# A change to a kernel

A Trainium2 kernel in raw Bass. Each change is traced through the code before it is run; then its result is given, and at the end why.

## The inputs

From the reference program:

~~~python
D_MODEL = 1024
BATCH = 1
SEQ = 256
DEPTH = 1
CHUNK = 64
Q_BLOCK = 128
MEM_LEN = 256
EPS = 1e-6
MLA_HEADS = 4
MLA_Q_RANK = 256
MLA_KV_RANK = 128
MLA_NOPE = 64
MLA_ROPE = 32
MLA_V = 128
ROPE_THETA = 10000.0
FOX_HEADS = 4
FOX_DIM = 64
CHK_HEADS = 4
CHK_DIM = 64
CHK_LEFT = 8
BAND = (CHK_LEFT + 1) * CHUNK
REL_MAX = 128
REL_SIZE = (CHUNK - 1) + REL_MAX + 1
A_WIDTH = MLA_HEADS * MLA_V
B_WIDTH = FOX_HEADS * FOX_DIM
C_WIDTH = CHK_HEADS * CHK_DIM
MIX_WIDTH = A_WIDTH + B_WIDTH + C_WIDTH
IN_SIZES = (MLA_Q_RANK, MLA_KV_RANK, MLA_ROPE,
            B_WIDTH, B_WIDTH, B_WIDTH, FOX_HEADS,
            C_WIDTH, C_WIDTH, C_WIDTH)
IN_WIDTH = sum(IN_SIZES)
IN_SPLIT_POINTS = tuple(int(v) for v in np.cumsum(IN_SIZES)[:-1])
CROSS_HEADS = 4
CROSS_DIM = 128
CROSS_WIDTH = CROSS_HEADS * CROSS_DIM
FFN_HIDDEN = ((-(-(8 * D_MODEL) // 3) + 255) // 256) * 256
DEPTH_2 = 2
N_EVEN = (DEPTH_2 + 1) // 2
N_ODD = DEPTH_2 // 2
GM_GROUPS = 4
GM_CH = D_MODEL // 8
def setup_inputs(seed=0):
    out = dict(first_inputs(seed))
    for name, value in second_inputs(seed + 1).items():
        if name != "x":
            out[name + "_2"] = value
    return out
def setup_inputs(seed=0):
    import zlib
    import numpy as np
    out = dict(_drawn_inputs(seed))
    spreads = {}
    factors = {'norm_cross': 8.0,
     'norm_mem': 6.01,
     'norm_mix_2': 5.898,
     'norm_ffn_2': 38.6,
     'ev_g_v_2': 41.723,
     'ev_b_s_2': 30.842,
     'ev_pool_scale_2': 22.169,
     'od_lam_q1_2': 64.0,
     'od_lam_k1_2': 64.0,
     'od_lam_q2_2': 131.375,
     'od_lam_k2_2': 7.397,
     'od_g_sub_2': 200.0,
     'final_norm_2': 22.5,
     'norm_ffn': 5.046}
    for name, (base, spread) in spreads.items():
        noise = np.random.default_rng([zlib.crc32(name.encode()), seed]).standard_normal(out[name].shape)
        drawn = base * np.exp(spread * noise) if base else spread * noise
        out[name] = jnp.asarray(drawn.astype(out[name].dtype))
    for name, factor in factors.items():
        out[name] = (out[name] * factor).astype(out[name].dtype)
    return out
~~~

## The kernel

This version passes the check below. Parts that the changes do not touch are left out, as marked.

~~~python
from contextlib import ExitStack
import numpy as np
import concourse.bass as bass
from concourse import mybir
P = 128
D = 1024
KT = D // P
T = 256
NB = T // P
EPS = 1e-6
NEG = -1e30
MLA_H, NOPE, ROPE, MLA_V = 4, 64, 32, 128
QK = NOPE + ROPE
FFN = 2816
FT = FFN // P
HEADS8, TOPK, NKEYS = 8, 16, 128
# ... lines 17 to 31 left out
SLOT = 4096
# ... lines 33 to 38 left out
CHOICE_TILES, GATE_TILES = 14, 12
# ... lines 40 to 43 left out
FILLERS = {("y", 0): 11, ("cross", 1): 8, ("ffn", 1): 8, ("mix_0", 0): 18, ("peer_0", 1): 10, ("sub", 0): 18, ("peer_1", 1): 10,
           "mix_1": 20, ("gu", 0): 6, ("probs", 0): 6, ("probs", 6): 6, ("probs", 8): 9, ("values", 4): 5, ("values", 6): 5, ("values", 15): 5}
COLS = {}
_at = 0
for _name, _n in (("norm_mix", 8), ("q_norm", 2), ("kv_norm", 1), ("out_norm", 8), ("norm_cross", 8),
                  ("norm_mem", 8), ("norm_ffn", 8), ("final_norm", 8), ("ada_b", 96),
                  ("norm_mix_2", 16), ("norm_ffn_2", 16), ("g_v", 4), ("pool_scale", 4), ("b_s", 4),
                  ("g_sub", 1), ("final_norm_2", 8), ("f_bias", 4)):
    COLS[_name] = (_at, _n)
    _at += _n
NCOLS = _at
def _plan():
    order = [("win", i) for i in range(5)] + [("mla",), ("ck",), ("cv",), ("wo", 0), ("wo", 1), ("wcq",), ("wco",)]
    order += [("gu", i) for i in range(FT // 2)] + [("down", i) for i in range(6)]
    order += [("ev", 0), ("ev", 1), ("ev", 2), ("evs",), ("evo", 0), ("evo", 1)] + [("pq", 0, i) for i in range(4)]
    order += [("od", i) for i in range(6)] + [("odo", 0), ("odo", 1)] + [("pq", 1, i) for i in range(4)]
# ... lines 60 to 66 stand in the diff
BLOCKS_A = 59
BUFFER = [b % 3 if b < BLOCKS_A else (b - BLOCKS_A) % 7 for b in range(ADA_BLOCKS)]
assert sum(BLOCKS_BEHIND.values()) == ADA_BLOCKS
SIZE = {("mla",): 2 * 384 + 768, ("evs",): 1024, ("down", 5): 2048}
SIZE |= {("win", i): KT * (WIN[i + 1] - WIN[i]) for i in range(5)}
# ... lines 72 to 77 left out
def program(nc, d, out):
    ctx = ExitStack()
    with ctx:
        def sb(name, n, dt=F32):
            return ctx.enter_context(nc.sbuf_tensor(name, [P, n], dt))
        sems = {}
        def sem(name):
            if name not in sems:
                sems[name] = ctx.enter_context(nc.semaphore(name))
            return sems[name]
        shared = (("HN", NB * D), ("HT", KT * T), ("ring", SLOTS * SLOT),
                  ("arena", T * NKEYS))
        with ExitStack() as whole_floats:
            hn_flat, ht_flat, ring, arena = [whole_floats.enter_context(nc.sbuf_tensor(name, [P, n], F32))[:, :] for name, n in shared]
        hn_r, ht_r, ring_r = [sb(f"{name}_rounded", n, F32R)[:, :] for name, n in shared[:3]]
# ... lines 93 to 100 stand in the diff
        cols = sb("cols", NCOLS)
        ident = sb("ident", P)[:, :]
        iota = sb("iota", P)[:, :]
        MOD = sb("MOD", 96)
        vec = sb("vec", 64)
        stat = sb("stat", 3 * 80)
        small = sb("small", 64)
        slots_t = sb("slots_t", 3 * T)[:, :].rearrange("p (a t) -> p a t", a=3)
        pos_i = sb("pos_i", NB, I32)
        ps = ctx.enter_context(nc.psum_tensor("ps", [P, 8, 512], F32))
        def col(name, i=0, n=None):
            a, w = COLS[name]
            return cols[:, a + i:a + i + (w if n is None else n)]
        class Region:
            def __init__(self, at=0):
                self.at = at
            def take(self, n, dt=None):
                a = arena[:, self.at:self.at + n]
                self.at += n
                assert self.at <= T * NKEYS, self.at
                return a if dt is None else a.bitcast(dt)
        def bc(a, n):
            return a.unsqueeze(2).to_broadcast([a.shape[0], a.shape[1], n])
        def r3(a, n):
            return a.rearrange("p (a b) -> p a b", a=n)
        w_high = r3(parts_r[:, 0:2 * SLOT], 2)
        ht_parts = [r3(parts_r[:, i * KT * T:(i + 1) * KT * T], KT) for i in (4, 5)]
        split_no = {name: i for i, name in enumerate(IN_PARTS)}
        one = Region()
        causal = r3(one.take(2 * T), NB)
        chunked = r3(one.take(2 * T), NB)
        tri = r3(one.take(2 * T), NB)
        rot = r3(one.take(2 * ROPE), NB)
        relb = one.take(2 * 4 * T).rearrange("p (b h k) -> p b h k", b=2, h=4)
        start_reuse = one.at
        pa = r3(one.take(2 * 416), NB)
        fqk = r3(one.take(4 * T), 4)
        pc = r3(one.take(2 * 260), NB)
        cqk = r3(one.take(4 * T), 4)
        pe_ = r3(one.take(2 * 256), NB)
        lat_n = r3(one.take(2 * 384), NB)
        lat_t = r3(one.take(3 * T), 3)
        mq = r3(one.take(2 * 384), NB)
        mq_t = r3(one.take(4 * T), 4)
        mkv = r3(one.take(2 * 768), NB)
# ... lines 146 to 157 stand in the diff
        ada_block = [arena[:, ada_at + i * D:ada_at + (i + 1) * D] for i in range(3)]
        c_row = arena[:, ada_at + 3 * D:ada_at + 4 * D]
        one.take(ada_at + 4 * D - one.at)
        cross_k = r3(one.take(4 * T), 4)
        cross_v = r3(one.take(2 * 512), NB)
        cross_q, cross_t = fqk, mq_t
        cross_o = r3(cqk.rearrange("p a b -> p (a b)"), NB)
        ffn = Region()
        ffn.take(2 * FT * T)
        act_high, act_low = [r3(act_parts_r[:, i * FT * T:(i + 1) * FT * T], FT) for i in range(2)]
        silu_g = r3(ffn.take(2 * 512), 2)
        diag_f = ffn.take(D)
        assert ffn.at <= parts_at
        x_rows = r3(arena[:, parts_at:parts_at + 2 * D], NB)
# ... lines 172 to 239 left out
        def norm(src, dst, segs, junk=None):
            return dict(src=src, dst=dst, segs=segs, junk=junk or dst)
        whole = [(0, D)]
        NORMS = {
# ... lines 244 to 258 left out
        at = 0
# ... lines 260 to 273 left out
        def unit_of(kind, b, g=0):
# ... lines 275 to 292 left out
            elif kind == "chk":
# ... lines 294 to 298 left out
                u["scale"], u["dv"], u["mask"] = 0.125, 64, "rel"
                u["out"] = ymix[:, b, 768:1024]
            elif kind == "cross":
                u["qk"] = [[(cross_q[:, h, b * P:(b + 1) * P], cross_k[:, h, :])] for h in range(4)]
                u["v"] = lambda kb, h: cross_v[:, kb, h * P:(h + 1) * P]
                u["scale"], u["dv"], u["mask"] = float(P) ** -0.5, 128, None
                u["out"] = cross_o[:, b, :]
            else:
# ... lines 307 to 311 left out
                u["scale"], u["dv"], u["mask"] = 0.125, 128, causal_3
# ... lines 313 to 321 left out
                sbuf, pbuf, ptbuf = (s_buf3, p_buf3, pt_buf3) if u["kind"] == "diff" else (s_buf, p_buf, pt_buf)
                u["s"], u["p"], u["pt"] = sbuf[:, n % 2], pbuf[:, n % 2], ptbuf[:, n % 2]
                n += 1
# ... lines 325 to 330 stand in the diff
        def weights_low(name):
# ... lines 332 to 338 stand in the diff
        def tile(name):
            return ps[:, tile_no[name] % 8, :]
# ... lines 341 to 360 left out
        act_l = r3(hn_r[:, 0:512], 2)
        act_h = r3(hn_r[:, 512:1024], 2)
# ... lines 363 to 373 left out
        def _(pe):
            def claim(name):
                i = len(tile_no)
                tile_no[name] = i
                if i >= 8:
                    pe.wait_ge(sem(f"drained{i % 8}"), i // 8)
                return ps[:, i % 8, :]
            def publish(ins, name):
                ins.then_inc(sem(f"filled{tile_no[name] % 8}"), 1)
                return sem(f"filled{tile_no[name] % 8}"), tile_no[name] // 8 + 1
            def in_parts(out_, w, x, first, last):
                for i, (p, q) in enumerate(((w[0], x[0]), (w[0], x[1]), (w[1], x[0]))):
                    mm = pe.matmul(out_, p, q, start=(first and i == 0), stop=(last and i == 2))
                return mm
# ... lines 388 to 397 stand in the diff
                        for k in range(KT):
# ... lines 399 to 414 stand in the diff
                    for k in range(nk):
                        if norm is not None and k % 4 == 0:
                            wait_drained(pe, (norm, b, k))
                        if ready is not None:
                            ready(b, k)
                        mm = pe.matmul(t[:, 0:n], src[:, k, b * P:(b + 1) * P], w[:, k, :],
                                       start=(k == 0), stop=(k == nk - 1))
                    released[chunk] = publish(mm, (name, b))
            def turned(chunk, name, src, w, n, norm=None):
                for i in range(n // 256):
                    t = claim((name, i))
                    for j in range(2):
                        for k in range(KT):
                            if norm is not None and i == j == k % 4 == 0:
                                for b in range(NB):
                                    wait_drained(pe, (norm, b, k))
                            mm = pe.matmul(t[:, j * T:(j + 1) * T], w[:, k, i * 256 + j * P:i * 256 + (j + 1) * P],
                                           src[:, k, :], start=(k == 0), stop=(k == KT - 1))
                    released[chunk] = publish(mm, (name, i))
            def fill(t, name):
                for _ in range(FILLERS.get(name, 0)):
                    pe.matmul(t[:, 0:P], ident, iota, start=True, stop=True)
            def turn(norm, nk=KT):
                n = NORMS[norm]
                for b in range(NB):
                    for i in range(0, nk, 4):
                        t = claim((norm, b, i))
# ... lines 442 to 463 left out
            def turn_probs(u):
                for half in range(2):
# ... lines 466 to 473 left out
                    publish(mm, ("pt", u["no"], half))
            def values(u):
                t = claim(("o", u["no"]))
# ... lines 477 to 482 left out
                publish(mm, ("o", u["no"]))
# ... lines 484 to 491 left out
            def spread(name, diag, n=8):
                pe.wait_ge(sem("diag"), SPREADS[name] + 1)
                for i in range(0, n, 4):
                    t = claim(("spread", name, i))
                    for k in range(i, i + 4):
                        mm = pe.matmul(t[:, (k - i) * P:(k - i + 1) * P], ones, diag[:, k * P:(k + 1) * P], start=True, stop=True)
                    publish(mm, ("spread", name, i))
            pe.wait_ge(sem("consts"), 48)
# ... lines 500 to 509 stand in the diff
                    turn("mem")
            wait_weights(pe, ("mla",))
            w = weights(("mla",))
            rows(("mla",), "mq", lat_t, r3(w[:, 0:768], 2), 384, 2, norm="lat")
            for half in range(2):
                for b in range(NB):
                    t = claim(("mkv", half, b))
# ... lines 517 to 529 stand in the diff
            pe.wait_ge(sem("masks"), 64)
            attention(ATT["self"])
            turn("y")
            for i in range(2):
                wait_weights(pe, ("wo", i))
                rows(("wo", i), ("wo", i), HT, r3(weights(("wo", i)), KT), 512, norm=None if i else "y")
            turn("cross")
            wait_weights(pe, ("wcq",))
            turned(("wcq",), "wcq", HT, r3(weights(("wcq",)), KT), 512, norm="cross")
            pe.wait_ge(sem("stored"), STORED["wcq"])
# ... lines 540 to 544 left out
            w = r3(weights(("wco",)), 4)
            for b in range(NB):
                for half in range(2):
                    t = claim(("wco", b, half))
                    for k in range(4):
                        mm = pe.matmul(t, cross_t[:, k, b * P:(b + 1) * P], w[:, k, half * 512:(half + 1) * 512],
                                       start=(k == 0), stop=(k == 3))
# ... lines 552 to 558 stand in the diff
                    spread("end1", diag_f)
                name = ("down", c)
                nk = 4 if c < 5 else 2
                w = parts(name, nk)
                pe.wait_ge(sem("act_ready"), (4 * c + nk) // 2)
                for k in range(nk):
                    kt = 4 * c + k
                    for b in range(NB):
                        for half in range(2):
                            mm = in_parts(down[2 * b + half], [a[:, kt, b * P:(b + 1) * P] for a in (act_high, act_low)],
                                          [p[:, k, half * 512:(half + 1) * 512] for p in w], kt == 0, kt == FT - 1)
                            if kt == FT - 1:
                                released[name] = publish(mm, ("down", b, half))
                if c < 5:
                    mm.then_inc(sem("down_read"), 1)
                    released[name] = (sem("down_read"), c + 1)
            def experts(l):
                turn(f"peer_{l}")
                def key_scores(h):
                    pe.wait_ge(sem("stored"), STORED[f"pq_{l}_{h}"])
                    t = claim((f"sc_{l}", h))
# ... lines 580 to 583 left out
                    publish(mm, (f"sc_{l}", h))
# ... lines 585 to 690 left out
            pe.wait_ge(sem("stored"), STORED["ev"])
# ... lines 692 to 718 left out
            wait_weights(pe, ("od", 0))
# ... lines 720 to 726 left out
            pe.wait_ge(sem("stored"), STORED["od"])
# ... lines 728 to 740 left out
        def _(act):
            own = [0]
            def step(ins):
                own[0] += 1
                ins.then_inc(sem("act_steps"), 1)
            def settle():
                act.wait_ge(sem("act_steps"), own[0])
            def root(name, x=None, arrived=None):
                n = NORMS[name]
                ns = len(n["segs"])
                for b in range(NB):
# ... lines 752 to 759 left out
                    for i, j, width in widths(n["segs"]):
                        ins = act.activation(rms[:, c + i:c + j], ss[:, c + i:c + j], ACT.Sqrt, bias=vec[:, 58:59] if name == "sub" else eps,
                                             scale=1.0 / width)
# ... lines 763 to 782 left out
            def stored(name):
# ... lines 784 to 786 left out
                act.sem_inc(sem("stored"), 1)
# ... lines 788 to 791 left out
            def high_part(name):
                n = split_no[name]
                wait_weights(act, name)
                if n >= 2:
                    s, v = released[IN_PARTS[n - 2]]
                    act.wait_ge(s, v)
                act.activation(weights_high(name), weights(name), ACT.Copy).then_inc(sem("weights_high"), 1)
# ... lines 799 to 817 left out
            act.wait_ge(sem("made"), 3)
            load_table(ACT.Sqrt)
            root("mix", arrived="x_loaded")
# ... lines 821 to 826 stand in the diff
            act.wait_ge(sem(f"drained{i % 8}"), i // 8 + 1)
# ... lines 828 to 847 stand in the diff
            step(act.activation(fz[:, 2], fz[:, 1], ACT.Exp))
            settle()
            act.activation(fz[:, 3], fz[:, 2], ACT.Ln, bias=unit).then_inc(sem("forget_ln"), 1)
            load_table(ACT.Exp)
            for name, dst in (("mq_t", mq_t), ("mk_t", mk_t)):
                for b in range(NB):
                    put(dst[0:QK, :, b * P:(b + 1) * P], (name, b, 0), src=lambda t: r3(t[0:QK, :], 4))
# ... lines 855 to 857 left out
            for b in range(NB):
                put(cross_v[:, b, :], ("cv", b))
            stored("cv")
# ... lines 861 to 867 left out
            high_part(("gu", 0))
            load_table(ACT.Exp)
            for i in range(2):
                put(cross_q[:, 2 * i:2 * i + 2].rearrange("p a t -> p (a t)"), ("wcq", i))
            stored("wcq")
            attention(ATT["cross"])
            load_table(ACT.Sqrt)
            for b in range(NB):
                put(cross_t[:, :, b * P:(b + 1) * P], ("cross_t", b, 0), src=lambda t: r3(t, 4))
# ... lines 877 to 879 left out
            high_part(("gu", 1))
            root("ffn", "wco")
            for i in range(FT // 2):
                if i >= 2:
                    act.wait_ge(sem("act_ready"), i - 1)
                put(silu_g[:, i % 2], (("gu", i), 0), ACT.Silu)
# ... lines 886 to 892 stand in the diff
            end, mix = NORMS["end1"]["col"], NORMS["mix_0"]["col"]
            for b in range(NB):
                act.wait_ge(sem("x_ready"), X_READY["down"] - NB + b + 1)
# ... lines 896 to 901 left out
                act.activation(HN[:, b, :], x_rows[:, b, :], ACT.Square, accum_out=ss[:, mix + b:mix + b + 1]).then_inc(sem("end_squares"), 1)
# ... lines 903 to 906 left out
            def sub_squares(b):
                act.wait_ge(sem("y_ready"), 2 + b)
                for i, (lo, hi) in enumerate(sub["segs"]):
                    c = sub["col"] + 8 * b + i
                    step(act.activation(HN[:, b, lo:hi], do[:, b, lo:hi], ACT.Square, accum_out=ss[:, c:c + 1]))
            def sub_root(b):
                c = slice(sub["col"] + 8 * b, sub["col"] + 8 * b + 8)
                settle()
                act.activation(rms[:, c], ss[:, c], ACT.Sqrt, bias=vec[:, 58:59], scale=1.0 / P).then_inc(sem("rooted"), 1)
            def experts(l):
# ... lines 917 to 929 left out
                def keep_scores(n):
                    act.wait_ge(sem("expert_scored"), l * TILES + n + 1)
                    dst = early[:, n] if n < CHOICE_TILES else meanwhile[:, n - CHOICE_TILES]
                    act.activation(dst, ps[:, 4 + n % 2, 0:T], ACT.Gelu).then_inc(sem("early_kept"), 1)
# ... lines 934 to 950 left out
                for n in range(1, EARLY + 1):
# ... lines 952 to 955 left out
                    if SPLIT_AT <= n < SPLIT_AT + KT:
                        k = n - SPLIT_AT
                        act.activation(ht_high[:, k], HT[:, k], ACT.Copy).then_inc(sem("ht_high"), 1)
# ... lines 959 to 1024 left out
        def _(dve):
            own = [0]
            def step(ins):
                own[0] += 1
                ins.then_inc(sem("dve_steps"), 1)
# ... lines 1030 to 1057 left out
            def scale_block(name, b):
                n, ns, r = minus_two_over_rms(name, b)
                for i, (lo, hi) in enumerate(n["segs"]):
                    ins = dve.tensor_scalar(n["dst"](b)[:, lo:hi], n["src"](b)[:, lo:hi], r[:, i:i + 1], -0.5, ALU.mult, ALU.mult)
# ... lines 1062 to 1065 left out
            def scale(name, blocks=range(NB)):
                for b in blocks:
                    scale_block(name, b)
            def gain(name, dst, g, shift=None, nk=KT):
                ins = None
                for b in range(NB if shift is None else 1):
                    for i in range(0, nk, 4):
                        j = min(i + 4, nk)
                        t = wait_tile(dve, (name, b, i))
                        if shift is None:
                            part = dst[:, i:j, b * P:(b + 1) * P]
                            ins = dve.tensor_tensor(part, r3(t[:, 0:(j - i) * P], j - i), bc(g[:, i:j], P), ALU.mult)
                        else:
                            for k in range(i, j):
                                ins = dve.tensor_scalar(dst[:, k, b * P:(b + 1) * P], t[:, (k - i) * P:(k - i + 1) * P], g[:, k:k + 1],
                                                        shift[:, k:k + 1], ALU.mult, ALU.add)
                                if k < j - 1:
                                    step(ins)
                        drained(ins, (name, b, i))
# ... lines 1085 to 1101 stand in the diff
            def wait_own_tile(name):
                i = tile_no[name]
                dve.wait_ge(sem(f"drained{i % 8}"), i // 8 + 1)
            def add_to_x(tiles, row=None, norm=None):
                for n, ((b, half), name) in enumerate(tiles):
                    t = wait_tile(dve, name)
                    part = X[:, b, half * 512:(half + 1) * 512]
                    if row is None:
# ... lines 1110 to 1115 left out
                    if half == 1:
# ... lines 1117 to 1120 left out
                        if b == 0 and norm is not None:
                            scale_block(norm, 0)
            def soft(u):
                k = u["no"] % 3
                for half in range(2):
                    t = wait_tile(dve, ("s", u["no"], half))
                    dst = u["s"][:, 2 * half:2 * half + 2, :]
                    if u["mask"] is None:
                        ins = dve.tensor_scalar(dst, r3(t, 2), u["scale"], None, ALU.mult)
                    else:
# ... lines 1131 to 1134 left out
                        ins = dve.scalar_tensor_tensor(out=dst, in0=r3(t, 2), scalar=u["scale"], in1=mask, op0=ALU.mult, op1=ALU.add)
# ... lines 1136 to 1138 left out
            def weigh(u):
# ... lines 1140 to 1150 left out
                if u["kind"] in ("fox", "chk"):
                    dst = u["out"].rearrange("p (a b n) -> p b a n", a=2, b=2)
                    src = t[:, 0:n].rearrange("p (b a n) -> p b a n", a=2, b=2)
                    w = w.rearrange("p (b a) -> p b a", b=2).unsqueeze(3).to_broadcast([P, 2, 2, u["dv"]])
                else:
                    dst = r3(u["out"] if u["kind"] != "diff" else dtmp[:, k, :], 4)
                    src, w = r3(t[:, 0:n], 4), bc(w, u["dv"])
                drained(dve.tensor_tensor(dst, src, w, ALU.mult), ("o", u["no"]))
# ... lines 1159 to 1174 left out
            def modulation(n):
                for b in range(ada_done[0], ada_done[0] + n):
# ... lines 1177 to 1180 left out
                    dve.tensor_tensor_reduce(out=x, in0=x, in1=c_row, scale=1.0, scalar=0.0, op0=ALU.mult, op1=ALU.add,
                                             accum_out=MOD[:, b:b + 1]).then_inc(sem("ada_block_read"), 1)
                ada_done[0] += n
            def add_ada_bias(l):
                dve.wait_ge(sem("ada_block_read"), (48, ADA_BLOCKS)[l])
                part = MOD[:, 48 * l:48 * l + 48]
                step(dve.tensor_tensor(part, part, col("ada_b", 48 * l, 48), ALU.add))
# ... lines 1188 to 1192 left out
            def diagonal(name, dst, v, n=8, factor=1.0):
                settle()
                dve.scalar_tensor_tensor(out=r3(dst[:, 0:n * P], n), in0=ident.unsqueeze(1).to_broadcast([P, n, P]), scalar=factor,
                                         in1=bc(v, P), op0=ALU.mult, op1=ALU.mult).then_inc(sem("diag"), 1)
            def rotate(dst1, dst2, x1, x2, c, s, tmp):
# ... lines 1198 to 1201 left out
                step(dve.tensor_tensor(dst1, tmp[0], tmp[1], ALU.subtract))
                step(dve.tensor_tensor(dst2, tmp[2], tmp[3], ALU.add))
            dve.memset(ones, 1.0).then_inc(sem("made"), 1)
            dve.memset(eps, EPS).then_inc(sem("made"), 1)
            dve.memset(unit, 1.0).then_inc(sem("made"), 1)
# ... lines 1207 to 1220 stand in the diff
            step(dve.tensor_scalar(fz[:, 2], fz[:, 0], -1.0, None, ALU.mult))
            settle()
# ... lines 1223 to 1228 stand in the diff
                c = rot[:, b, 0:16].unsqueeze(1).to_broadcast([P, 4, 16])
                s = rot[:, b, 16:32].unsqueeze(1).to_broadcast([P, 4, 16])
                tmp = [r3(rtmp[:, i, :], 4) for i in range(4)]
# ... lines 1232 to 1243 left out
            step(dve.scalar_tensor_tensor(out=fz[:, 1], in0=fz[:, 0], scalar=0.0, in1=fz[:, 3], op0=ALU.min, op1=ALU.subtract))
# ... lines 1245 to 1252 left out
            scale("y")
            gain("y", HT, col("out_norm"))
            add_to_x([((b, i), (("wo", i), b)) for i in range(2) for b in range(NB)], norm="cross")
            scale("cross", [1])
            gain("cross", HT, col("norm_cross"))
            modulation(3)
            low_part(("gu", 0))
# ... lines 1260 to 1263 left out
            low_part(("gu", 1))
            modulation(2)
            add_to_x([((b, half), ("wco", b, half)) for b in range(NB) for half in range(2)], norm="ffn")
            scale("ffn", [1])
            gain("ffn", HT, col("norm_ffn"))
            split_ht()
            for i in range(FT // 2):
                dve.wait_ge(sem("silu"), i + 1)
                t = wait_tile(dve, (("gu", i), 1))
                drained(dve.tensor_tensor(act_f[:, i % 2], r3(silu_g[:, i % 2], 2), r3(t, 2), ALU.mult), (("gu", i), 1))
                wait_own_tile((("gu", i), 1))
                pair = slice(2 * i, 2 * i + 2)
                step(dve.tensor_copy(act_high[:, pair], act_f[:, i % 2]))
# ... lines 1277 to 1283 stand in the diff
                modulation(2)
                if c + 2 < 6:
                    low_part(("down", c + 2))
                modulation(1)
            add_ada_bias(0)
            end, mix = NORMS["end1"]["col"], NORMS["mix_0"]["col"]
            def end_add(b):
                for half in range(2):
                    t = wait_tile(dve, ("down", b, half))
                    part = X[:, b, half * 512:(half + 1) * 512]
                    drained(dve.tensor_tensor(part, part, t, ALU.add), ("down", b, half))
                wait_own_tile(("down", b, 0))
                wait_own_tile(("down", b, 1))
                dve.sem_inc(sem("x_ready"), 1)
            def end_times_row(b):
                for half in range(2):
                    c = slice(half * 512, (half + 1) * 512)
                    t = wait_tile(dve, ("spread", "end1", 4 * half))
                    ins = dve.tensor_tensor(x_rows[:, b, c], X[:, b, c], t, ALU.mult)
# ... lines 1303 to 1349 left out
            def experts(l):
# ... lines 1351 to 1371 left out
                for i in range(4):
                    m = slice(4 * i, 4 * i + 4)
                    for h in (2 * i, 2 * i + 1):
                        dve.wait_ge(sem("stored"), STORED[f"sc_{l}_{h}"])
# ... lines 1376 to 1464 left out
                def u_arrived(n, turn=None):
                    count = 16 * (l * LATE // E_SLOTS + (n - EARLY) // E_SLOTS + 1)
                    dve.wait_ge(sem(f"expert_u{n % E_SLOTS}_arrived"), count if turn is None else turn * (16 * STEP // E_SLOTS) + count)
                def v_arrived(n, turn=None):
                    count = 16 * (l * len(range(n % E_SLOTS, TILES, E_SLOTS)) + n // E_SLOTS + 1)
                    dve.wait_ge(sem(f"expert_v{n % E_SLOTS}_arrived"), count if turn is None else turn * (16 * STEP // E_SLOTS) + count)
# ... lines 1471 to 1588 left out
            dve.wait_ge(sem("stored"), STORED["vg"])
# ... lines 1590 to 1607 left out
            dve.wait_ge(sem("stored"), STORED["ev"])
# ... lines 1609 to 1620 left out
            for g in range(0, 4, 2):
                t = wait_tile(dve, ("mixed", g))
                drained(dve.tensor_tensor(HT[:, 4 + g:6 + g, :], r3(t, 2), bc(col("pool_scale", g, 2), T), ALU.mult), ("mixed", g))
            wait_own_tile(("mixed", 2))
            dve.sem_inc(sem("h_ready"), 1)
            modulation(14)
            add_ada_bias(1)
            dve.wait_ge(sem("stored"), STORED["g1_0"])
# ... lines 1629 to 1682 left out
            for a in range(2):
                dve.wait_ge(sem("stored"), STORED[f"od{2 * a + 1}"])
# ... lines 1685 to 1707 left out
            dve.wait_ge(sem("stored"), STORED["g1_1"])
# ... lines 1709 to 1716 left out
            def step(ins):
                own[0] += 1
                ins.then_inc(sem("pool_steps"), 1)
# ... lines 1720 to 1750 left out
        def _(sp):
            for b in range(NB):
                sp.dma_start(X[:, b, :], d["x"][:, b * D:(b + 1) * D]).then_inc(sem(f"x_loaded{b}"), 16)
            sp.dma_start(cols[:, :], d["cols"]).then_inc(sem("consts"), 16)
            sp.dma_start(ident, d["perm"][:, 0:P]).then_inc(sem("consts"), 16)
            sp.dma_start(iota, d["perm"][:, P:2 * P]).then_inc(sem("consts"), 16)
            def load(i):
                name = STREAM[i]
                if i >= SLOTS:
                    s, v = released[STREAM[i - SLOTS]]
                    sp.wait_ge(s, v)
                sp.dma_start(weights(name), d["stream"][i, :, 0:SIZE.get(name, SLOT)]).then_inc(sem(f"arrived{i % SLOTS}"), 16)
            def load_experts(l):
# ... lines 1764 to 1766 left out
                def fetch_early(n):
                    if n >= P_SLOTS:
                        sp.wait_ge(sem("expert_scored"), base + n - P_SLOTS + 1)
                    sp.dma_start(pre_u[:, n % P_SLOTS], u[n]).then_inc(sem(f"early_u{n % P_SLOTS}_arrived"), 16)
                def fetch_u(s, src, free=None):
                    if free is not None:
                        sp.wait_ge(sem("expert_scored"), free)
                    sp.dma_start(exp_u[:, s, :], src).then_inc(sem(f"expert_u{s}_arrived"), 16)
                def fetch_v(s, src, free=None, split=None):
                    if split is not None:
                        sp.wait_ge(sem("expert_v"), split)
                    if free is not None:
                        sp.wait_ge(sem("expert_used"), free)
                    sp.dma_start(exp_v[:, s, :], src).then_inc(sem(f"expert_v{s}_arrived"), 16)
                def chunk_read(i):
                    s, v = released[("pq", l, i)]
                    sp.wait_ge(s, v)
# ... lines 1784 to 1795 left out
                for n in range(E_SLOTS, EARLY):
# ... lines 1797 to 1800 left out
                    if n in U_AT:
                        j = EARLY + U_AT.index(n)
                        sp.wait_ge(sem("early_read"), l + 1)
# ... lines 1804 to 1818 left out
                sp.wait_ge(sem("expert_used"), (l + 1) * (TILES + 1))
            def load_keys(l):
                sp.dma_start(keys_t.rearrange("p s n -> p (s n)"), d["keys"][l]).then_inc(sem("keys_loaded"), 16)
            load(0)
            sp.dma_start(mem.rearrange("p b n -> p (b n)"), d["mem"]).then_inc(sem("mem_loaded"), 16)
            load(1)
            sp.dma_start(arena[:, 0:3 * 2 * T], d["masks"]).then_inc(sem("masks"), 16)
            sp.dma_start(rot.rearrange("p b n -> p (b n)"), d["rot"]).then_inc(sem("masks"), 16)
            sp.dma_start(relb.rearrange("p b h k -> p (b h k)"), d["rel"]).then_inc(sem("masks"), 16)
            sp.dma_start(pos_i[:, :], d["pos"]).then_inc(sem("masks"), 16)
            fetched = [0]
            def fetch_block():
                b = fetched[0]
                if b == 0:
                    sp.wait_ge(sem("stored"), STORED["cv"])
                if BUFFER[b] in BUFFER[:b]:
                    sp.wait_ge(sem("ada_block_read"), max(a for a in range(b) if BUFFER[a] == BUFFER[b]) + 1)
                sp.dma_start(ada_block[BUFFER[b]], d["ada"][b]).then_inc(sem(f"ada_block{BUFFER[b]}_arrived"), 16)
                fetched[0] += 1
            for i in range(2, len(STREAM)):
                name = STREAM[i]
                if name == ("evs",):
                    sp.wait_ge(sem("x_ready"), X_READY["end1"])
                    sp.dma_start(pool_mat.rearrange("p s g t -> p (s g t)"), d["pool"]).then_inc(sem("pool_mat"), 16)
                    sp.dma_start(tri_2, d["masks"][:, 4 * T:4 * T + P]).then_inc(sem("pool_mat"), 16)
                if name == ("evs",):
                    for _ in range(BLOCKS_BEHIND[("pool",)]):
                        fetch_block()
                    load_keys(0)
# ... lines 1848 to 1855 stand in the diff
                    fetch_block()
                if name in (("pq", 0, 3), ("pq", 1, 3)):
                    load_experts(name[1])
                if name == ("pq", 0, 3):
                    sp.dma_start(causal_3.rearrange("p b k -> p (b k)"), d["masks"][:, 0:2 * T]).then_inc(sem("consts3"), 16)
                    sp.dma_start(inv_f, d["inv_f"]).then_inc(sem("consts3"), 16)
                    sp.dma_start(lam_in.rearrange("p a n -> p (a n)"), d["lam"]).then_inc(sem("consts3"), 16)
            for b in range(NB):
                sp.wait_ge(sem("x_ready"), X_READY["end2"] - NB + b + 1)
                sp.dma_start(out[0, b * P:(b + 1) * P, :], HN[:, b, :]).then_inc(sem("written"), 16)
            sp.wait_ge(sem("written"), 16 * NB)
H_READY = {n: i + 1 for i, n in enumerate(("mix", "lat", "mem", "y", "cross", "ffn", "mix_0", "even_y", "peer_0", "mix_1", "sub", "peer_1"))}
X_READY = {n: NB * (i + 1) for i, n in enumerate(("wo", "wco", "down", "end1", "mix_0", "peer_0", "mix_1", "peer_1", "end2"))}
def head_stores(l):
    return [f"pq_{l}_0", f"sc_{l}_0", f"pq_{l}_1"] + [n for h in range(2, HEADS8) for n in (f"pq_{l}_{h}", f"sc_{l}_{h - 1}")] + [f"sc_{l}_{HEADS8 - 1}"]
STORED = {n: i + 1 for i, n in enumerate(("pc", "win", "mla", "cv", "wcq", "vg", "ev", "g1_0", *head_stores(0),
                                          "od1", "od3", "od", "g1_1", *head_stores(1)))}
SPREADS = {n: i for i, n in enumerate(("end1", "b_s", "g1_0", "g2_0", "g1_1", "g2_1", "end2"))}
def _tiles(w):
    k, n = w.shape
    return w.reshape(k // P, P, n).transpose(1, 0, 2).reshape(P, -1)
def _layout(a):
    f = np.float32
    m = {k: np.asarray(v) for k, v in a.items()}
    stream = np.zeros((len(STREAM), P, SLOT), f)
    w_in, ckv, gu, down = m["w_in"][0], m["w_ckv"][0], m["w_gu"][0], m["w_down"][0]
    ev, od = m["ev_w_in_2"][0], m["od_w_in_2"][0]
# ... lines 1883 to 1917 left out
    def cv(x):
        return np.asarray(x).reshape(-1, P).T
    parts = {"norm_mix": cv(m["norm_mix"]), "q_norm": cv(m["q_norm"]), "kv_norm": cv(m["kv_norm"]), "out_norm": cv(m["out_norm"]),
# ... lines 1921 to 1925 left out
    cols = np.zeros((P, NCOLS), f)
# ... lines 1927 to 1968 left out
~~~

## The check

Each version is built for the chip and then run in the instruction-level simulator with its race detector on. The run must end, and the outputs must be finite and agree with the reference within bounds. A version can fail by a data race, a semaphore race, a deadlock, NaN or inf, wrong values, a read of memory that it has not written, or a refusal by the build. The simulator fills memory that was never written with NaN and refuses most reads of bytes that still belong to an earlier tile.

## Change 1, to the kernel above

~~~diff
--- before.py
+++ after.py
@@ -60,7 +60,8 @@
     return order
 STREAM = _plan()
 WIN = (0, 416, 928, 1188, 1700, 1956)
-IN_PARTS = [("gu", i) for i in range(FT // 2)] + [("down", i) for i in range(6)] + [("od", i) for i in range(1, 6)]
+START_PARTS = [("win", i) for i in range(1, 5)] + [("ck",), ("cv",)]
+IN_PARTS = START_PARTS + [("gu", i) for i in range(FT // 2)] + [("down", i) for i in range(6)] + [("od", i) for i in range(1, 6)]
 ADA_BLOCKS = 96
 BLOCKS_BEHIND = {("wcq",): 3, ("gu", 0): 6, ("gu", 1): 5, ("ev", 0): 3, ("ev", 1): 3, ("pool",): 11, ("evs",): 9, ("evo", 1): 14}
 BLOCKS_BEHIND |= {name: 3 for name in [("gu", i) for i in range(3, 11)] + [("down", i) for i in range(6)]}
@@ -93,8 +94,7 @@
         parts_at = 13600
         act_parts_r = sb("act_parts", 2 * FT * T, F32R)[:, :]
         sb("arena_before", parts_at - 2 * FT * T)
-        parts_r = sb("parts", 3 * SLOT, F32R)[:, :]
-        sb("arena_behind", T * NKEYS - parts_at - 3 * SLOT)
+        parts_r = sb("parts", T * NKEYS - parts_at, F32R)[:, :]
         HN = hn_flat.rearrange("p (b n) -> p b n", b=NB)
         HT = ht_flat.rearrange("p (k t) -> p k t", k=KT)
         X = sb("X", NB * D)[:, :].rearrange("p (b n) -> p b n", b=NB)
@@ -146,12 +146,15 @@
         mk = r3(one.take(2 * 384), NB)
         mk_t = r3(one.take(4 * T), 4)
         rtmp = r3(one.take(4 * 64), 4)
+        start_ht = [r3(a, KT) for a in (hn_r, parts_r[:, one.at - parts_at:one.at - parts_at + KT * T])]
         flb = one.take(2 * 4 * T).rearrange("p (b h k) -> p b h k", b=2, h=4)
         nfl = one.take(2 * 4 * P).rearrange("p (b h k) -> p b h k", b=2, h=4)
+        start_high = r3(parts_r[:, one.at - parts_at:one.at - parts_at + 2 * SLOT], 2)
         ymix = r3(one.take(2 * D), NB)
         s_buf = one.take(2 * D).rearrange("p (u m k) -> p u m k", u=2, m=4)
         p_buf = one.take(2 * D).rearrange("p (u m k) -> p u m k", u=2, m=4)
         pt_buf = one.take(2 * D).rearrange("p (u m a q) -> p u m a q", u=2, m=4, a=2)
+        mem_parts = [r3(parts_r[:, one.at - parts_at + i * KT * T:one.at - parts_at + (i + 1) * KT * T], KT) for i in (1, 0)]
         mem_t = r3(one.take(KT * T), KT)
         mem = r3(one.take(2 * D), NB)
         ada_at = parts_at + 3 * SLOT
@@ -325,6 +328,7 @@
         tile_no = {}
         chunk_no = {name: i for i, name in enumerate(STREAM)}
         released = {}
+        HT_PARTS = {"mix": 4, "mem": 8, "ffn": 12, "od": 16}
         def weights(name):
             s = chunk_no[name] % SLOTS
             return ring[:, s * SLOT:s * SLOT + SIZE.get(name, SLOT)]
@@ -332,7 +336,8 @@
             s = chunk_no[name] % SLOTS
             return ring_r[:, s * SLOT:s * SLOT + SIZE.get(name, SLOT)]
         def weights_high(name):
-            return w_high[:, split_no[name] % 2, 0:SIZE.get(name, SLOT)]
+            buffers = start_high if name in START_PARTS else w_high
+            return buffers[:, split_no[name] % 2, 0:SIZE.get(name, SLOT)]
         def wait_weights(eng, name):
             i = chunk_no[name]
             eng.wait_ge(sem(f"arrived{i % SLOTS}"), 16 * (i // SLOTS + 1))
@@ -388,10 +393,11 @@
             def parts(name, nk=KT):
                 pe.wait_ge(sem("weights_low"), split_no[name] + 1)
                 return r3(weights_high(name), nk), r3(weights_low(name), nk)
-            def turned_in_parts(name, ht_ready=None):
+            def turned_in_parts(name, ht_ready=None, x=ht_parts, to=None):
                 w = parts(name)
+                to = name if to is None else to
                 for i in range(2):
-                    t = claim((name, i))
+                    t = claim((to, i))
                     if i == 0:
                         fill(t, name)
                     for j in range(2):
@@ -399,16 +405,18 @@
                             if ht_ready is not None and i == j == k % 2 == 0:
                                 pe.wait_ge(sem("ht_parts"), ht_ready + k // 2 + 1)
                             c = slice(i * 256 + j * P, i * 256 + (j + 1) * P)
-                            mm = in_parts(t[:, j * T:(j + 1) * T], [p[:, k, c] for p in w], [h[:, k, :] for h in ht_parts], k == 0, k == KT - 1)
-                    released[name] = publish(mm, (name, i))
-            def rows_in_parts(name):
-                pe.wait_ge(sem("ht_parts"), 8)
+                            mm = in_parts(t[:, j * T:(j + 1) * T], [p[:, k, c] for p in w], [h[:, k, :] for h in x], k == 0, k == KT - 1)
+                    released[name] = publish(mm, (to, i))
+            def rows_in_parts(name, ht_ready=HT_PARTS["od"], x=ht_parts, to=None):
+                pe.wait_ge(sem("ht_parts"), ht_ready)
                 w = parts(name)
+                to = name if to is None else to
+                n = w[0].shape[2]
                 for b in range(NB):
-                    t = claim((name, b))
+                    t = claim((to, b))
                     for k in range(KT):
-                        mm = in_parts(t, [h[:, k, b * P:(b + 1) * P] for h in ht_parts], [p[:, k, :] for p in w], k == 0, k == KT - 1)
-                    released[name] = publish(mm, (name, b))
+                        mm = in_parts(t[:, 0:n], [h[:, k, b * P:(b + 1) * P] for h in x], [p[:, k, :] for p in w], k == 0, k == KT - 1)
+                    released[name] = publish(mm, (to, b))
             def rows(chunk, name, src, w, n, nk=KT, norm=None, ready=None):
                 for b in range(NB):
                     t = claim((name, b))
@@ -500,10 +508,14 @@
             pe.wait_ge(sem("made"), 3)
             turn("mix")
             for i in range(5):
-                wait_weights(pe, ("win", i))
-                n = WIN[i + 1] - WIN[i]
-                w = r3(weights(("win", i)), KT)
-                (turned if i in (1, 3) else rows)(("win", i), ("win", i), HT, w, n, norm=None if i else "mix")
+                name = ("win", i)
+                if i == 0:
+                    wait_weights(pe, name)
+                    rows(name, name, HT, r3(weights(name), KT), WIN[1], norm="mix")
+                elif i in (1, 3):
+                    turned_in_parts(name, 0 if i == 1 else None, start_ht)
+                else:
+                    rows_in_parts(name, HT_PARTS["mix"], start_ht)
                 if i == 1:
                     turn("lat", 3)
                 if i == 2:
@@ -517,13 +529,12 @@
                     mm = pe.matmul(t[:, 0:384], lat_t[:, 2, b * P:(b + 1) * P], w[:, 768 + half * 384:768 + (half + 1) * 384],
                                    start=True, stop=True)
                     released[("mla",)] = publish(mm, ("mkv", half, b))
-            wait_weights(pe, ("ck",))
-            turned(("ck",), "ck", mem_t, r3(weights(("ck",)), KT), 512, norm="mem")
+            pe.wait_ge(sem("ht_parts"), HT_PARTS["mem"])
+            turned_in_parts(("ck",), None, mem_parts, "ck")
             pe.wait_ge(sem("roped"), 1)
             turn_heads("mq_t", mq, QK, 4)
             turn_heads("mk_t", mk, QK, 4)
-            wait_weights(pe, ("cv",))
-            rows(("cv",), "cv", mem_t, r3(weights(("cv",)), KT), 512)
+            rows_in_parts(("cv",), HT_PARTS["mem"], mem_parts, "cv")
             pe.wait_ge(sem("heads_turned"), 4)
             pe.wait_ge(sem("stored"), STORED["win"])
             pe.wait_ge(sem("forget"), 1)
@@ -552,7 +563,7 @@
                     released[("wco",)] = publish(mm, ("wco", b, half))
             turn("ffn")
             for i in range(FT // 2):
-                turned_in_parts(("gu", i), ht_ready=0 if i == 0 else None)
+                turned_in_parts(("gu", i), ht_ready=HT_PARTS["ffn"] - 4 if i == 0 else None)
             down = [claim(("down", b, half)) for b in range(NB) for half in range(2)]
             for c in range(6):
                 if c == 5:
@@ -821,6 +832,8 @@
             act.wait_ge(sem("mem_loaded"), 16)
             root("mem")
             act.wait_ge(sem("consts"), 48)
+            high_part(("win", 1))
+            high_part(("win", 2))
             for b in range(NB):
                 put(pa[:, b, :], (("win", 0), b), src=lambda t: t[:, 0:416])
             i = tile_no[(("win", 0), 1)]
@@ -828,20 +841,24 @@
             root("lat")
             for i in range(2):
                 put(fqk[:, 2 * i:2 * i + 2].rearrange("p a t -> p (a t)"), (("win", 1), i))
+            high_part(("win", 3))
             for b in range(NB):
                 put(pc[:, b, :], (("win", 2), b), src=lambda t: t[:, 0:260])
             stored("pc")
+            high_part(("win", 4))
             for i in range(2):
                 put(cqk[:, 2 * i:2 * i + 2].rearrange("p a t -> p (a t)"), (("win", 3), i))
             for b in range(NB):
                 put(pe_[:, b, :], (("win", 4), b), src=lambda t: t[:, 0:256])
             stored("win")
+            high_part(("ck",))
             for b in range(NB):
                 put(mq[:, b, :], ("mq", b), src=lambda t: t[:, 0:384])
             for half in range(2):
                 for b in range(NB):
                     put(mkv[:, b, half * 384:(half + 1) * 384], ("mkv", half, b), src=lambda t: t[:, 0:384])
             stored("mla")
+            high_part(("cv",))
             for i in range(2):
                 put(cross_k[:, 2 * i:2 * i + 2].rearrange("p a t -> p (a t)"), ("ck", i))
             act.wait_ge(sem("forget_in"), 1)
@@ -886,7 +903,7 @@
                 t = tile_no[(("gu", i), 0)]
                 act.wait_ge(sem(f"drained{t % 8}"), t // 8 + 1)
                 act.sem_inc(sem("silu"), 1)
-                high_part(IN_PARTS[i + 2])
+                high_part(IN_PARTS[len(START_PARTS) + i + 2])
             for c in range(2, 6):
                 high_part(("down", c))
             load_table(ACT.Sqrt)
@@ -1085,17 +1102,17 @@
                 wait_own_tile((name, b, i))
                 settle()
                 dve.sem_inc(sem("h_ready"), 1)
-            def split_ht():
+            def split_ht(src=HT, dst=ht_parts):
                 quarter = [slice(2 * q, 2 * q + 2) for q in range(4)]
-                step(dve.tensor_copy(ht_parts[0][:, quarter[0]], HT[:, quarter[0]]))
+                step(dve.tensor_copy(dst[0][:, quarter[0]], src[:, quarter[0]]))
                 for q in range(4):
                     if q < 3:
-                        step(dve.tensor_copy(ht_parts[0][:, quarter[q + 1]], HT[:, quarter[q + 1]]))
+                        step(dve.tensor_copy(dst[0][:, quarter[q + 1]], src[:, quarter[q + 1]]))
                         settle(1)
                     else:
                         settle()
                     k = quarter[q]
-                    dve.tensor_tensor(ht_parts[1][:, k], HT[:, k], ht_parts[0][:, k].bitcast(F32), ALU.subtract).then_inc(sem("ht_parts"), 1)
+                    dve.tensor_tensor(dst[1][:, k], src[:, k], dst[0][:, k].bitcast(F32), ALU.subtract).then_inc(sem("ht_parts"), 1)
             def low_part(name):
                 dve.wait_ge(sem("weights_high"), split_no[name] + 1)
                 dve.tensor_tensor(weights_low(name), weights(name), weights_high(name).bitcast(F32), ALU.subtract).then_inc(sem("weights_low"), 1)
@@ -1207,14 +1224,20 @@
             dve.wait_ge(sem("consts"), 48)
             scale("mix")
             gain("mix", HT, col("norm_mix"))
+            split_ht(HT, start_ht)
+            scale("mem")
+            low_part(("win", 1))
+            low_part(("win", 2))
+            scale("lat")
+            lat_g = cols[:, COLS["q_norm"][0]:COLS["q_norm"][0] + 3]
+            gain("lat", lat_t, lat_g, nk=3)
+            low_part(("win", 3))
+            gain("mem", mem_t, col("norm_mem"))
+            low_part(("win", 4))
+            split_ht(mem_t, mem_parts)
             dve.wait_ge(sem("masks"), 64)
             for h in range(4):
                 step(dve.tensor_tensor(relb[:, :, h, :], relb[:, :, h, :], chunked, ALU.add))
-            scale("mem")
-            scale("lat")
-            lat_g = cols[:, COLS["q_norm"][0]:COLS["q_norm"][0] + 3]
-            gain("lat", lat_t, lat_g, nk=3)
-            gain("mem", mem_t, col("norm_mem"))
             dve.wait_ge(sem("stored"), STORED["pc"])
             step(dve.tensor_tensor(fz[:, 0], pc[:, :, 256:260], col("f_bias").unsqueeze(1).to_broadcast([P, NB, 4]), ALU.add))
             settle()
@@ -1223,6 +1246,8 @@
             step(dve.tensor_tensor(fz[:, 1], fz[:, 0], fz[:, 2], ALU.min))
             settle()
             dve.sem_inc(sem("forget_in"), 1)
+            low_part(("ck",))
+            low_part(("cv",))
             dve.wait_ge(sem("stored"), STORED["mla"])
             for b in range(NB):
                 q = mq[:, b, :].rearrange("p (h n) -> p h n", h=4)
@@ -1277,7 +1302,7 @@
                 settle()
                 dve.tensor_tensor(act_low[:, pair], act_f[:, i % 2], act_high[:, pair].bitcast(F32), ALU.subtract).then_inc(sem("act_ready"), 1)
                 modulation(1)
-                low_part(IN_PARTS[i + 2])
+                low_part(IN_PARTS[len(START_PARTS) + i + 2])
                 modulation(2)
             diagonal("end1", diag_f, col("final_norm"))
             for c in range(5):
@@ -1848,8 +1873,8 @@
                 if name == ("od", SLOTS):
                     sp.wait_ge(sem("x_ready"), X_READY["peer_0"])
                     load_keys(1)
-                if name == ("ck",):
-                    sp.wait_ge(sem("h_ready"), H_READY["mem"])
+                if name == ("wcq",):
+                    sp.wait_ge(sem("stored"), STORED["cv"])
                     sp.dma_start(c_row, d["c_row"]).then_inc(sem("c_loaded"), 16)
                 load(i)
                 for _ in range(BLOCKS_BEHIND.get(name, 0)):
~~~

### Trace

1. Inventory, in diff order.
- `START_PARTS` puts six chunks in front of `IN_PARTS`, so `split_no` shifts by 6.
- `parts_r` grows over the arena tail.
- `start_ht`, `start_high` and `mem_parts` are F32R views of live arena and `hn_r` bytes.
- `HT_PARTS` renumbers the `ht_parts` counts.
- `weights_high` picks its buffers by name.
- `turned_in_parts` and `rows_in_parts` gain `x`, `to`, a width and a count.
- PE: win 1-4, ck and cv run in parts; gu 0 waits from 8.
- ACT: six `high_part` calls, and an index shift in the gu loop.
- DVE: `split_ht` takes arguments; two splits and six `low_part` calls; `masks` and relb move later; same index shift.
- SP: the `c_row` load moves from ck to wcq and waits on `stored` cv.

2. Tensor sizes. `act_parts` is 2*22*256 = 11264, the filler 13600-11264 = 2336, and `parts` 32768-13600 = 19168. The sum is 32768, the arena size, so the aliasing stays aligned and the total does not grow.

3. Addresses in arena floats. relb ends at 3648, pa 4480, fqk 5504, pc 6024, cqk 7048, pe_ 7560, lat_n 8328, lat_t 9096, mq 9864, mq_t 10888, mkv 12424, mk 13192, mk_t 14216, rtmp 14472. `start_ht[1]` is 14472..16520, exactly flb. nfl is 16520..17544. `start_high` is 17544..25736, exactly ymix, s_buf, p_buf, pt_buf. mem_t is 25736..27784 and mem 27784..29832. `mem_parts` is ordered (1, 0), so the high part lies on mem and the low part on mem_t. The last offset in `parts_r` is 16232, inside 19168.

4. Can `split_ht(HT, start_ht)` overwrite HN while PE transposes it? `gain("mix")` takes every mix tile through `wait_tile` before the split, and a tile is published by its last transpose. PE matmuls complete in program order, as the Trainium skill's tensor-engine page states. The gain ends with `wait_own_tile` and `settle()`, so HT has landed too. Closed. Where the mem norm writes is in left-out lines; nothing printed places it on HN.

5. Is the mem split sound in place? High goes to mem, whose transposes are finished by the end of `gain("mem")`. For each quarter, `mem_t - high` overwrites the same `mem_t` elements, while the next copy reads another quarter. Of the copies, `settle(1)` leaves only the next quarter's outstanding; the last trip settles all of them. The source and high values are present at every subtraction.

6. `ht_parts` counts. The mix split ends at 4, mem at 8, ffn at 12, od at 16. Win 1 waits for 1, 2, 3, 4 at k = 0, 2, 4, 6. Win 2 waits 4. Win 3 has `None` but follows win 2. Ck is preceded by a wait for 8. Gu 0 waits 9..12. The `rows_in_parts` default is 16. The od calls are in left-out lines; a call using the default gets the new count.

7. High buffers. `split_no`: win 1-4 are 0-3, ck 4, cv 5, gu 0 is 6. Win 3 reuses buffer 0 after `released` of win 1, win 4 buffer 1 after win 2, ck after win 3, cv after win 4. These releases are publications of the last matmul on the tile, and each matmul follows `weights_low`, hence DVE's read of high. Gu 0 now waits on ck and uses `w_high[0]`; parity is still even. The loop index `6 + i + 2` gives gu 2 at i = 0, gu 7 at i = 5 and down 1 at i = 10. ACT and DVE visit names in one order, so `weights_high` and `weights_low` values 1..6 belong to the intended chunks.

8. Shapes. Win 1 and 3 have 4096 floats, win 2 has 8*260 = 2080, win 4 has 2048. `rows_in_parts` takes n = 260 and 256 and writes `t[:, 0:n]`, within a 512-column bank. The published keys `("ck", i)` and `("cv", b)` match the `put` keys. Win keys also match. The operands are SBUF F32R views written by ACT Copy or DVE; the PE output is PSUM.

9. Does an engine cycle arise? ACT makes high win 1 and 2 before pa, so DVE makes low 1 and 2 and PE can run win 1 and turn lat. `scale("lat")` needs ACT's lat root, which needs pa from win 0 only. High win 3 needs win 1 published. DVE then takes `gain("mem")`, which needs win 2 and turn mem on PE; low 2 is already done. High win 4 follows `stored("pc")` and needs win 2. Win 3 and 4 then run, then mla. The split of mem follows low win 4 and needs nothing from mla. Closed for the first half.

10. Second half. High ck needs win 3, and DVE reaches low ck after `stored` pc. ACT puts mq and mkv, signals mla, and makes high cv after win 4. Low cv then lets DVE pass to the `stored` mla wait and rope, which feeds `roped` for PE. PE ck needs low 5 only, and its cv stands after roped. ACT's `forget_in` wait is met before low ck. No cycle.

11. PSUM claims. Mix 0-3, win 0 4-5, win 1 6-7, lat 8-9, win 2 10-11, mem 12-15, win 3 16-17, win 4 18-19, mq 20-21, mkv 22-25, ck 26-27. Win 3 needs lat drained, which DVE does before low win 3. Win 4 needs win 2 drained by ACT before high win 4. Mq needs mem tiles 12-13 drained by `gain("mem")`, before any mla dependence. Closed.

12. Later writers over the overlays. flb lies under `start_ht[1]`. Its writer is left out; the PE forget work stands behind `wait_ge(forget)`, after all win matmuls. s_buf, p_buf and pt_buf are used by attention, issued on PE after cv, so filled score tiles imply cv is finished. HN is reused by norm y, after the attention outputs.

13. DMA moves. `c_row` is 28960..29984 and overlaps the high mem part. Its wait is `stored` cv, which ACT signals after draining cv, hence after PE's last mem read. The ada blocks from 25888 wait for the same count. Cv does not depend on wcq, and wo 0/1 were issued earlier, so SP cannot block its own condition. `load(i)` of a ring slot still uses `released`, now set from the in-parts matmuls after both high and low accesses. The moved `masks` wait still precedes the relb add.

14. Weighing. No printed fault survives. The riskiest new access is the high mem part under `c_row`, closed by `sp.wait_ge(sem("stored"), STORED["cv"])`. Next is ck/cv high under the attention buffers, closed by PE order. The remaining doubt is in left-out norm destinations and early writers of flb. The forecast is a pass.

Verdict before the run: it passes the check (chance of passing: 80 in 100).

### Result

The version passed the check. It also gave the right result on a Trainium2 chip.

## Why change 1 passed

A near version failed with a data race:

~~~text
RaceCondition: Single-core race (core 0)
WRITE(parts) without proper synchronization with prior op READ(parts) which is PE instruction #964, but this WRITE is only synchronized with PE instructions through #941.
Prior Instruction I-1184 :  PE Matmult out=[dt.float32@ps_set+1536:[[4096, 128], [1, 256]]] in=[dt.float32r@parts_set+12032:[[19168, 128], [1, 256]], dt.float32r@parts_set+3840:[[19168, 128], [1, 128]]] start_tensor_calc=False stop_tensor_calc=False tile_size=(128, 128) tile_position=(0, 0) 
[cut]
~~~

From that version to this one:

~~~diff
--- before.py
+++ after.py
@@ -904,5 +904,5 @@
                 act.wait_ge(sem(f"drained{t % 8}"), t // 8 + 1)
                 act.sem_inc(sem("silu"), 1)
-                high_part(IN_PARTS[i + 2])
+                high_part(IN_PARTS[len(START_PARTS) + i + 2])
             for c in range(2, 6):
                 high_part(("down", c))
@@ -1303,5 +1303,5 @@
                 dve.tensor_tensor(act_low[:, pair], act_f[:, i % 2], act_high[:, pair].bitcast(F32), ALU.subtract).then_inc(sem("act_ready"), 1)
                 modulation(1)
-                low_part(IN_PARTS[i + 2])
+                low_part(IN_PARTS[len(START_PARTS) + i + 2])
                 modulation(2)
             diagonal("end1", diag_f, col("final_norm"))
~~~

The easiest place to break is the pair of loop indexes. `START_PARTS` puts six names in front of `IN_PARTS`, so the feed-forward loops must ask for `IN_PARTS[len(START_PARTS) + i + 2]`. At i = 0 that is index 8, `("gu", 2)`, whose high part waits on the release of `("gu", 0)` before reusing `w_high[0]`.

The near version kept `IN_PARTS[i + 2]`. At i = 0 that is `("win", 3)`. Its guard in `high_part` is the release of `("win", 1)`, met long before. `weights_high` then picks `start_high[0]`, offsets 3944 to 8039 of `parts`, across the two `w_high` buffers (0 to 8191).

The message fits. The matmul reads `parts_set+12032`, which is 10240 + 7 * 256, the low `ht_parts` at k = 7, and `parts_set+3840`, which is 7 * 512 + 256, `w_high[0]` at k = 7, i = 1, j = 0. Its 128 columns, 3840 to 3967, overlap the write from 3944. ACT had waited only for the first `("gu", 0)` tile. The message is cut before it names the writer, but of the two lines that differ only the ACT one writes `parts`: the DVE line's `low_part` writes the ring. The counts agree: the matmul is the 23rd of the second tile, and 941 + 23 = 964.

The deciding rule comes from the code: in the feed-forward loops, reuse of a high buffer is ordered only by the `released` entry of the name two places back.

The trace in hindsight. The forecast was right. Step 7 decided it: it recounted the shifted index as gu 2 at i = 0, gu 7 at i = 5 and down 1 at i = 10, and tied each reuse to the release two names back. It did not state that `start_high` and `w_high` overlap at offsets 3944 to 8191, which is what a wrong index would hit. The destination of the mem norm in step 4, the od calls in step 6 and the writer of flb in step 12 rested on left-out lines; the passing run, race detector on, settles these doubts for the simulator, and the chip gave the right result too.

To carry over. When names are put in front of a list that loops index by number, recompute the first and last name each loop picks on every engine, and check which release guards the buffer and which bytes it shares with other views.
